# A change to a kernel

A Trainium2 kernel in Tile. Each change is traced through the code before it is run; then its result is given, and at the end why.

## The inputs

From the reference program:

~~~python
D_MODEL = 1024
BATCH = 1
SEQ = 512
DEPTH = 1
N_HEADS_A = 8
HEAD_DIM = 64
WIDTH_A = N_HEADS_A * HEAD_DIM
KV_RANK = 128
IDX_HEADS = 8
IDX_DIM = 64
TOPK_MAX = 256
N_HEADS_B = 8
WIDTH_B = N_HEADS_B * HEAD_DIM
BLOCK_Q = 128
N_BUCKETS = 32
MAX_EXACT = N_BUCKETS // 2
MAX_DISTANCE = 128
ATTN_SCALE = HEAD_DIM ** -0.5
IDX_SCALE = (IDX_HEADS ** -0.5) * (IDX_DIM ** -0.5)
N_GROUPS = 4
EXPERTS_PER_GROUP = 8
N_EXPERTS = N_GROUPS * EXPERTS_PER_GROUP
D_EXPERT = 256
TOP_K_INNER = 2
PLE_DIM = 256
EPS = 1e-6
_COLS = [
    ("q_a", WIDTH_A),
    ("c_kv", KV_RANK),
    ("q_idx", IDX_HEADS * IDX_DIM),
    ("k_idx", IDX_DIM),
    ("w_idx", IDX_HEADS),
    ("qkv_b", 3 * WIDTH_B),
    ("gate_a", D_MODEL),
    ("gate_b", D_MODEL),
]
IN_COLS = sum(c for _, c in _COLS)
kernel_name = "hybrid_dsa_stickbreak_hmoe_block"
_drawn_inputs = setup_inputs
def setup_inputs(seed: int = 0) -> dict:
    key = jax.random.key(seed)
    ks = jax.random.split(key, 24)
    f32 = jnp.float32
    def nrm(k, shape, fan_in):
        return jax.random.normal(k, shape, f32) * (fan_in ** -0.5)
    def gain(k, shape):
        return 1.0 + 0.05 * jax.random.normal(k, shape, f32)
    return {
        "x": jax.random.normal(ks[0], (BATCH, SEQ, D_MODEL), f32),
        "p": jax.random.normal(ks[1], (DEPTH, BATCH, SEQ, PLE_DIM), f32),
        "attn_norm": gain(ks[2], (DEPTH, D_MODEL)),
        "w_in": nrm(ks[3], (DEPTH, D_MODEL, IN_COLS), D_MODEL),
        "kv_norm": gain(ks[4], (DEPTH, KV_RANK)),
        "w_uk": nrm(ks[5], (DEPTH, N_HEADS_A, KV_RANK, HEAD_DIM), KV_RANK),
        "w_uv": nrm(ks[6], (DEPTH, N_HEADS_A, KV_RANK, HEAD_DIM), KV_RANK),
        "rel_bias": 0.5 * jax.random.normal(ks[7], (N_BUCKETS, N_HEADS_A), f32),
        "w_branch_a": nrm(ks[8], (DEPTH, WIDTH_A, D_MODEL), WIDTH_A),
        "w_branch_b": nrm(ks[9], (DEPTH, WIDTH_B, D_MODEL), WIDTH_B),
        "w_out": nrm(ks[10], (DEPTH, D_MODEL, D_MODEL), D_MODEL),
        "ffn_norm": gain(ks[11], (DEPTH, D_MODEL)),
        "w_r1": nrm(ks[12], (DEPTH, D_MODEL, N_GROUPS), D_MODEL),
        "b_r1": 0.01 * jax.random.normal(ks[13], (DEPTH, N_GROUPS), f32),
        "w_r2": nrm(ks[14], (DEPTH, N_GROUPS, D_MODEL, EXPERTS_PER_GROUP), D_MODEL),
        "b_r2": 0.01 * jax.random.normal(ks[15], (DEPTH, N_GROUPS, EXPERTS_PER_GROUP), f32),
        "w_gate": nrm(ks[16], (DEPTH, N_EXPERTS, D_MODEL, D_EXPERT), D_MODEL),
        "w_up": nrm(ks[17], (DEPTH, N_EXPERTS, D_MODEL, D_EXPERT), D_MODEL),
        "w_down": nrm(ks[18], (DEPTH, N_EXPERTS, D_EXPERT, D_MODEL), D_EXPERT),
        "ple_norm": gain(ks[19], (DEPTH, D_MODEL)),
        "w_ple_gate": nrm(ks[20], (DEPTH, D_MODEL, D_MODEL), D_MODEL),
        "w_ple": nrm(ks[21], (DEPTH, PLE_DIM, D_MODEL), PLE_DIM),
        "final_norm": gain(ks[22], (D_MODEL,)),
    }
def setup_inputs(seed=0):
    import zlib
    import numpy as np
    out = dict(_drawn_inputs(seed))
    spreads = {}
    factors = {'kv_norm': 3.131, 'b_r1': 8.0, 'b_r2': 6.96, 'ple_norm': 18.36}
    for name, (base, spread) in spreads.items():
        noise = np.random.default_rng([zlib.crc32(name.encode()), seed]).standard_normal(out[name].shape)
        drawn = base * np.exp(spread * noise) if base else spread * noise
        out[name] = jnp.asarray(drawn.astype(out[name].dtype))
    for name, factor in factors.items():
        out[name] = (out[name] * factor).astype(out[name].dtype)
    return out
~~~

## The kernel

This version passes the check below. Parts that the changes do not touch are left out, as marked.

~~~python
import math
from contextlib import ExitStack
import numpy as np
import concourse.bass as bass
import concourse.tile as tile
from concourse import mybir
from concourse._compat import with_exitstack
F32 = mybir.dt.float32
F32R = mybir.dt.float32r
I32 = mybir.dt.int32
AF = mybir.ActivationFunctionType
ALU = mybir.AluOpType
AX = mybir.AxisListType
PSUM = bass.MemoryType.PSUM
DRAM = bass.MemoryType.DRAM
P = 128
S = 512
D = 1024
NT = S // P
KD = D // P
H = 8
HD = 64
EPS = 1e-6
NEG = -1.0e30
MASKED = -3.0e38
TAKEN = -3.4e38
N_SEL = 128
C_QA, C_CKV, C_QI, C_KI, C_WI = 0, 512, 640, 1152, 1216
C_QB, C_KB, C_VB, C_GA = 1224, 1736, 2248, 2760
def host_consts():
    c = np.zeros((P, 1280), np.float32)
    i = np.arange(P)
    c[:, 0:128] = np.eye(P)
    c[:, 128:256] = -(i[:, None] >= i[None, :]).astype(np.float32)
    c[:, 256:384] = (i[:, None] < i[None, :]).astype(np.float32)
    c[:, 384:896] = np.arange(512)[None, :]
    d = np.maximum(255 - np.arange(384), 0)
    big = 16 + np.floor(np.log(np.maximum(d, 1) / 16.0) / math.log(8.0) * 16 + 1e-9).astype(np.int64)
    bucket = np.where(d < 16, d, np.minimum(big, 31))
    c[:32, 896:1280] = (np.arange(32)[:, None] == bucket[None, :])
    return c
@with_exitstack
def hybrid_layer_kernel(ctx: ExitStack, tc: tile.TileContext, x, p, attn_norm, w_in, kv_norm, w_uk, w_uv,
# ... lines 44 to 46 left out
    cp = ctx.enter_context(tc.tile_pool(name="const", bufs=1))
    ps = ctx.enter_context(tc.tile_pool(name="ps", bufs=1, space=PSUM))
    dr = ctx.enter_context(tc.tile_pool(name="dr", bufs=1, space=DRAM))
    turn = {"pj": 0, "at": 0, "aa": 0}
    def bank(i, name):
        return ps.tile([P, S], F32, tag=f"bank{i}", bufs=1, name=name)
    def rotate(key, first, n, name):
        turn[key] += 1
        return bank(first + turn[key] % n, name)
    def pj(name):
        return rotate("pj", 0, 2, name)
    def at(name):
        return rotate("at", 2, 5, name)
    def aa(name):
        return rotate("aa", 5, 2, name)
    def ov(name):
        return bank(7, name)
    def mm3(o, lhs, rhs, first=True, last=True):
        nc.tensor.matmul(o, lhs[0], rhs[0], start=first, stop=False)
        nc.tensor.matmul(o, lhs[0], rhs[1], start=False, stop=False)
        nc.tensor.matmul(o, lhs[1], rhs[0], start=False, stop=last)
    V = nc.vector
    def pin(made):
        traced = list(nc.cur_bb.bb.instructions)
        at_ = next(i for i in reversed(range(len(traced))) if traced[i] is made.ins)
        prev = next((i for i in reversed(traced[:at_]) if i.engine == made.ins.engine
                     and not isinstance(i, mybir.InstRegisterMove)), None)
        if prev is not None:
            tc.add_manual_dep(made.ins, prev.name,
                              mybir.DependencyInfo(mybir.DependencyClass.NoSync, mybir.DependencyReason.DATA))
        return made
    nc.scalar.preload_act_table_set("natural_log_exp_and_others")
    xin = tc.alloc_tile_pool(name="xin", bufs=4, side="right")
    xs = []
    for t in range(NT):
        xt = xin.tile([P, D], F32, name="xt")
        nc.sync.dma_start(xt, x[0, t * P:(t + 1) * P, :])
        xs.append(xt)
    cst_sb = cp.tile([P, 640], F32, name="cst_sb")
    nc.scalar.dma_start(cst_sb[:, 0:128], cst[:, 0:128])
    norms = cp.tile([32, P], F32, name="norms")
# ... lines 88 to 95 left out
    relb = cp.tile([32, H], F32, name="relb")
    negones = cp.tile([P, P], F32R, name="negones")
    V.memset(negones.bitcast(F32), -1.0)
    mhalf = cp.tile([P, 1], F32, name="mhalf")
    V.memset(mhalf, -0.5)
    gains = cp.tile([P, 32], F32, name="gains")
    negtri, strict_r, ones_r = [cp.tile([P, P], F32R, name=n) for n in ("negtri", "strict_r", "ones_r")]
    V.memset(ones_r.bitcast(F32), 1.0)
    def rstd_of(ss, dst, n, hold=lambda made: made):
        hold(V.tensor_scalar(dst, ss, 1.0 / n, EPS, op0=ALU.mult, op1=ALU.add))
        hold(nc.gpsimd.tensor_tensor(dst, dst, mhalf.to_broadcast([P, dst.shape[1]]), op=ALU.pow))
    def split(hi, lo, raw, on="act", gain=None, hold=lambda made: made):
        if on == "pool":
            hold(nc.gpsimd.tensor_scalar(hi, raw, 1.0 if gain is None else gain, 1.0, op0=ALU.mult, op1=ALU.mult))
        else:
            hold(nc.scalar.activation(hi, raw, AF.Copy, scale=1.0 if gain is None else gain))
        if gain is None:
            hold(V.tensor_sub(lo, raw, hi.bitcast(F32)))
        else:
            hold(V.scalar_tensor_tensor(lo, raw, gain, hi.bitcast(F32), op0=ALU.mult, op1=ALU.subtract))
    res = tc.alloc_tile_pool(name="res", bufs=1, reuse_waits="tile")
    prj = tc.alloc_tile_pool(name="prj", bufs=1, reuse_waits="tile")
    wpool = tc.alloc_tile_pool(name="wpool", bufs=1, reuse_waits="tile")
    AHEAD = 1
    def w_in_cols(c0, n=P, k0=0, nk=KD):
        return [(0, nk * n, dict(k=nk), w_in[0, k0 * P:(k0 + nk) * P, c0:c0 + n].rearrange("(k p) c -> p k c", p=P))]
# ... lines 122 to 124 left out
    FILLS = ([("kb", 0), ("qb", 0)] + [("v", i) for i in range(4)] + [("kb", 1), ("qb", 1), ("ckv", 0),
# ... lines 126 to 139 left out
        for b, src in ((1, w_branch_b), (0, w_branch_a)):
            plan["br", b, c] = [(0, 1024, dict(k=4), src[0, :, c * 256:(c + 1) * 256].rearrange("(k p) c -> p k c", p=P))]
    for nh in range(2):
# ... lines 143 to 149 left out
    def w_load():
        key = w_keys[w_pos[0]]
        w_pos[0] += 1
        raw = wpool.tile([P, 1024], F32, tag="wraw", bufs=3, name="wraw")
        for lo_, hi_, kw, src in plan[key]:
            nc.sync.dma_start(raw[:, lo_:hi_].rearrange("p (k c) -> p k c", **kw), src)
        w_raw[key] = raw
    def w_split():
# ... lines 158 to 161 left out
        raw = w_raw.pop(key)
        n = plan[key][-1][1]
        if key[0] == "wo" and key[1] == 1:
            both = res.tile([P, 2, 1024], F32R, tag="o", bufs=4, name="wo1")
            hi, lo = both[:, 0, :], both[:, 1, :]
        else:
            hi = wpool.tile([P, 1024], F32R, tag="whi", bufs=2, name="whi")
            lo = wpool.tile([P, 1024], F32R, tag="wlo", bufs=2, name="wlo")
        split(hi[:, :n], lo[:, :n], raw[:, :n], on="pool", **(dict(hold=pin) if w_pos[1] <= 2 else {}))
        w_ready[key] = (hi[:, :n], lo[:, :n])
    def take(key, k=KD, ahead=AHEAD):
        want = w_keys.index(key)
        while w_pos[1] <= min(want + ahead, len(w_keys) - 1):
            w_split()
        return [a.rearrange("p (k c) -> p k c", k=k) for a in w_ready.pop(key)]
    os_ = [[res.tile([P, 4, S], F32R, tag="o", bufs=4, name=f"o{b}_{c}") for c in ("hi", "lo")] for b in "ab"]
    hT = [prj.tile([P, KD, S], F32R, tag="hT", bufs=2, name="hT_" + c) for c in ("hi", "lo")]
    gate_d = dr.tile([16, P, S], F32, name="gate_d")
# ... lines 180 to 182 left out
    ss = cp.tile([P, 4], F32, name="ss1")
    for t in range(NT):
        xt = xs[t]
        junk = xin.tile([P, D], F32, tag="junk", name="junk", bufs=1)
# ... lines 187 to 196 left out
    def turn_x(t, k):
        nc.tensor.transpose(tps[k][:, t * P:(t + 1) * P], xs[t][:, k * P:(k + 1) * P], ident)
# ... lines 199 to 202 left out
    def split_x(k):
        turn_x(NT - 1, k)
        split(hT[0][:, k, :], hT[1][:, k, :], tps[k], gain=gains[:, k:k + 1], hold=pin)
    def key_index(k):
        mm3(kp[:72], [w[:, k, :] for w in wki], [a[:, k, :] for a in hT], first=k == 0, last=k == KD - 1)
# ... lines 208 to 220 left out
    def proj_fm(key, dst, t0=0):
        w = take(key)
        for k in range(KD):
            mm3(dst[:, t0:], (w[0][:, k, :], w[1][:, k, :]), (hT[0][:, k, t0:], hT[1][:, k, t0:]),
                first=k == 0, last=k == KD - 1)
    att = tc.alloc_tile_pool(name="att", bufs=1)
    TMP, TMH = 18, 6
    def tmp(name, dt=F32):
        return att.tile([P, S], dt, tag="tmp", bufs=TMP, name=name)
    def tmpw(m, name, dt=F32):
        if m <= 256:
            return att.tile([P, 256], dt, tag="tmh", bufs=TMH, name=name)
        return tmp(name, dt)
    def stack_q(src, r0, t0=0):
        q = att.tile([P, S], F32R, tag="qs", bufs=4, name="qs")
        o0 = 64 - r0
        nc.scalar.activation(q[r0:r0 + 64, t0:], src[r0:r0 + 64, t0:], AF.Copy)
        V.tensor_sub(q[o0:o0 + 64, t0:], src[r0:r0 + 64, t0:], q[r0:r0 + 64, t0:].bitcast(F32))
        return q
    def stack_k(src, r0):
        k = att.tile([P, 2, S], F32R, tag="ks", bufs=3, name="ks")
        o0 = 64 - r0
        nc.scalar.activation(k[r0:r0 + 64, 0], src[r0:r0 + 64], AF.Copy)
        nc.scalar.activation(k[o0:o0 + 64, 0], src[r0:r0 + 64], AF.Copy)
        V.tensor_sub(k[r0:r0 + 64, 1], src[r0:r0 + 64], k[r0:r0 + 64, 0].bitcast(F32))
        V.tensor_sub(k[o0:o0 + 64, 1], src[r0:r0 + 64], k[r0:r0 + 64, 0].bitcast(F32))
        return k
# ... lines 248 to 256 left out
    widx = att.tile([P, NT, H], F32, name="widx")
    work = {qb: att.tile([P, (qb + 1) * P], F32, name=f"work{qb}") for qb in range(4)}
    def idx_proj(c):
        qp = pj("qidx_ps")
        proj_fm(("qi", c), qp, P)
        return [stack_q(qp, 64 * hh, P) for hh in range(2)]
# ... lines 263 to 278 left out
    def f_t5():
        relw = tmpw(P, "relw")[:32, :P]
        V.tensor_copy(relw.rearrange("b (r h) -> b r h", h=H), relb[:, None, :].to_broadcast([32, P // H, H]))
        rv = pj("rv_ps")
        nc.tensor.matmul(rv[:, :384], relw, onehot[:32, :384], start=True, stop=True)
        rvs = tmp("rvs")
        V.tensor_copy(rvs[:, :384], rv[:, :384])
        rv_d = late["rv_d"] = dr.tile([P * H, 384], F32, name="rv_d")
        nc.sync.dma_start(rv_d.rearrange("(i q) m -> q i m", q=P), rvs[:, None, :384].to_broadcast([P, H, 384]))
    def f_t5_load():
        rv_d = late["rv_d"]
        t5 = late["t5"] = att.tile([P, H, 256], F32, name="t5")
        nc.sync.dma_start(t5, bass.AP(tensor=rv_d.tensor, offset=rv_d.offset + 127,
                                      ap=[[H * 384 - 1, P], [384, H], [1, 256]]))
    def index_weights():
        wp = pj("widx_ps")
        for t in range(NT):
            nc.tensor.transpose(wp[:, t * H:(t + 1) * H], widxT[64:72, t * P:(t + 1) * P], ident[64:72, 64:72])
        V.tensor_scalar(widx.rearrange("p t h -> p (t h)"), wp[:, :NT * H], (H ** -0.5) * (HD ** -0.5), None, op0=ALU.mult)
# ... lines 298 to 307 left out
    def topk_rounds():
        for qb in range(1, 4):
# ... lines 310 to 313 left out
            for i in range(N_SEL // 8):
                top8 = att.tile([P, 8], F32, tag="top8", name="top8", bufs=2)
# ... lines 316 to 321 left out
    def run_rounds(n):
        for _ in range(n):
            next(rounds, None)
    heads = {}
    def fill(f):
        kind, i = f
        if kind in ("kb", "qb", "qa"):
# ... lines 329 to 331 left out
            t = att.tile([P, S], F32, tag=tag, bufs=3 if kind == "kb" else 4, name=tag)
            nc.scalar.activation(t, pp, AF.Copy, scale=sc)
            heads[f] = t
        elif kind == "v":
            c, kh = i // 2, i % 2
            if i == 0:
                late["vb"] = att.tile([P, NT, S], F32, tag="v", bufs=2, name="vb")
# ... lines 339 to 360 left out
        elif kind == "uv":
            uhi, ulo = take(f, 2)
            uk = late["uk"] = att.tile([P, 2, S], F32R, name="uk")
            V.tensor_copy(uk[:, 0], uhi[:, 0])
            V.tensor_copy(uk[:, 1], ulo[:, 0])
            va = late["va"] = att.tile([P, NT, S], F32, tag="v", bufs=2, name="va")
# ... lines 367 to 376 left out
    def ckv_norm():
        sps = pj("css_ps")
        for t in range(NT):
            nc.tensor.matmul(sps[:, t:t + 1], late["sq"][:, t * P:(t + 1) * P], ones_r.bitcast(F32)[:, 0:1], start=True, stop=True)
        rc = late["rc"] = att.tile([P, NT], F32, name="rc")
        rstd_of(sps[:, :NT], rc, P)
    def ckv_scale():
        rbp = pj("rb_ps")
        for t in range(NT):
            nc.tensor.transpose(rbp[:, t * P:(t + 1) * P], late["rc"][:, t:t + 1].to_broadcast([P, P]), ident)
        cT = late["cT"]
        V.tensor_mul(cT, cT, rbp)
        late["cs"] = [tmp("cs", F32R) for _ in range(2)]
        split(late["cs"][0], late["cs"][1], cT)
    def evac_o(b, pr, o_ps):
        split(os_[b][0][:, pr, :], os_[b][1][:, pr, :], o_ps)
    BANK = {0: (0, 0), 1: (1, 0), 2: (2, 0), 3: (1, 384)}
    WID = {0: 512, 1: 512, 2: 256}
    ORDER = ((1, (1, 3)), (2, (2,)), (0, (0,)))
    hb = {}
    def strict_causal(t, b):
        if b == 1:
            ap = t.rearrange("p (a c) -> p a c", c=P)[:, 0:4:3, :]
            pat = [[0, 2], [1, P]]
        else:
            ap, pat = t[:, :P], [[1, P]]
        nc.gpsimd.affine_select(ap, ap, pattern=pat, compare_op=ALU.is_gt, fill=0.0, base=0, channel_multiplier=-1)
    def b_stack(h):
        hb[h] = {"qk": (stack_q(heads["qb", h // 2], 64 * (h % 2)), stack_k(heads["kb", h // 2], 64 * (h % 2)))}
# ... lines 406 to 420 left out
        for b, _ in ORDER:
            nc.scalar.activation(ts[b], ts[b], AF.Exp, scale=-1.0)
        for b, _ in ORDER:
# ... lines 424 to 426 left out
        for b, _ in ORDER:
# ... lines 428 to 449 left out
    def b_out(pr):
        o_ps = pj("ob_ps")
        for j in range(4):
            b, c0 = BANK[j]
            for hh in range(2):
                h = 2 * pr + hh
                nc.tensor.matmul(o_ps[64 * hh:64 * hh + 64, j * P:], late["vb"][:, j, h * HD:(h + 1) * HD],
                                 hb[h]["av"][b][:, c0:c0 + (4 - j) * P], start=j == 0, stop=j == 3)
        evac_o(1, pr, o_ps)
    ua = {}
    sa = {}
    def a_stack(pr):
        ka = pj("ka_ps")
        uk = late["uk"]
        mm3(ka, [uk[:, i, pr * P:(pr + 1) * P] for i in range(2)], late["cs"])
        sa[pr] = ([stack_q(heads["qa", pr], 64 * hh) for hh in range(2)], [stack_k(ka, 64 * hh) for hh in range(2)])
# ... lines 466 to 478 left out
    def a_logits(u):
# ... lines 480 to 482 left out
        for hh in range(2):
# ... lines 484 to 489 left out
            st = att.tile([P, 4], F32, tag="st", bufs=4, name="st")
# ... lines 491 to 525 left out
    NF = len(FILLS)
    ZF = [3, 6, 10, 14, 18, 22, 25, 29]
    SF, UA = [z + 3 for z in ZF], [17 + u for u in range(16)]
    at_fill = {}
    def when(i, fn, *a):
        at_fill.setdefault(i, []).append((fn, a))
# ... lines 532 to 551 left out
    for i in range(max(at_fill) + 1):
# ... lines 553 to 560 left out
        if i == 0:
            idx_score(3, idx_last)
        run_rounds(48 if i + 2 >= UA[0] else (3, 3, 3, 3, 4)[i % 5])
    att.release()
    br = tc.alloc_tile_pool(name="br", bufs=1, reuse_waits="tile")
    xp = tc.alloc_tile_pool(name="xp", bufs=1, side="right", reuse_waits="tile")
    x2 = xp.tile([P, NT, D], F32, name="x2")
    mwa = tc.alloc_tile_pool(name="mwa", bufs=1, side="right", reuse_waits="tile")
    NA, NC, NB = 2, 2, 3
    G, E = 4, 8
    NE, NPR = G * E, G * E // 2
    slots = {"a": (mwa, NA, "mw"), "p": (mwa, 1, "pw"), "e": (mwa, 1, "pe")}
    wq = {}
    NU = 3 * NPR
    loaded = [0]
    only_b = []
    def slot(which, dt, name):
        pool, n, tag = slots[which]
        return pool.tile([P, 2, 2048], dt, tag=tag, bufs=n, name=name)
    def next_slot(n):
        if only_b:
            return "cb"[n % (NC + NB) >= NC]
        return "acb"[sum(n % (NA + NC + NB) >= m for m in (NA, NA + NC))]
    queue = []
    DEPTH = 3
    def queue_load(dma):
        if len(queue) >= DEPTH:
            tc.add_manual_dep(dma.ins, queue[-DEPTH].ins.name,
                              mybir.DependencyInfo(mybir.DependencyClass.Sync, mybir.DependencyReason.DATA))
        queue.append(dma)
    def load_experts(upto, after=()):
        while loaded[0] < min(upto, NU):
            n = loaded[0]
            i, u = n // 3, n % 3
            w_ = wq[i, u] = slot(next_slot(n), F32, "ew")
            for j in range(2):
                if u < 2:
                    src = (w_gate, w_up)[j][0, 2 * i:2 * i + 2].rearrange("e (p k) f -> p e (k f)", k=KD)
                    load = nc.sync.dma_start(w_[:, j, :].rearrange("p (e c) -> p e c", e=2), src[:, :, u * D:(u + 1) * D])
                else:
                    load = nc.sync.dma_start(w_[:, j, :], w_down[0, 2 * i + j].rearrange("(p k) f -> p (k f)", k=2))
                queue_load(load)
                for a in after:
                    tc.add_manual_dep(load.ins, a.ins.name,
                                      mybir.DependencyInfo(mybir.DependencyClass.Sync, mybir.DependencyReason.DATA))
            loaded[0] += 1
    ple = {}
    def ple_load():
        both = slot("p", F32, "wpe")
        ple["w"] = both[:, 0, :].rearrange("p (k d) -> p k d", k=2)
        queue_load(nc.sync.dma_start(ple["w"], w_ple[0].rearrange("(k p) d -> p k d", p=P)))
        ple["p"] = both[:, 1, :D].rearrange("p (t c) -> p t c", t=NT)
        ple["pT"] = both[:, 1, D:].rearrange("p (k t) -> p k t", k=2)
        queue_load(nc.sync.dma_start(ple["p"], p[0, 0].rearrange("(t p) c -> p t c", p=P)))
        ple["pe"] = slot("e", F32, "pe").rearrange("p a (b d) -> p (a b) d", b=2)
    def ple_turn():
        for k in range(2):
            tp = at("pT_ps2")
            for t in range(NT):
                nc.tensor.transpose(tp[:, t * P:(t + 1) * P], ple["p"][:, t, k * P:(k + 1) * P], ident)
            nc.scalar.activation(ple["pT"][:, k, :], tp, AF.Copy)
    def ple_part(t, nh):
        pp = at("pe_ps")
        for k in range(2):
            nc.tensor.matmul(pp, ple["pT"][:, k, t * P:(t + 1) * P], ple["w"][:, k, nh * S:(nh + 1) * S],
                             start=k == 0, stop=k == 1)
        nc.scalar.activation(ple["pe"][:, t, nh * S:(nh + 1) * S], pp, AF.Copy)
    mh, ml = [prj.tile([P, KD, S], F32R, tag="hT", bufs=2, name=n) for n in ("mh", "ml")]
    sgs = {}
    def load_gates(m):
        for b in range(2):
            sgs[b, m] = br.tile([P, S], F32, tag="sg", bufs=6, name="sg")
            nc.sync.dma_start(sgs[b, m], gate_d[8 * b + m])
# ... lines 634 to 656 left out
    gpm = cp.tile([P, KD], F32, name="gpm")
    nc.scalar.dma_start(gpm, ffn_norm[0].rearrange("(p k) -> p k", k=KD))
    wr = xp.tile([P, KD, 36], F32, name="wr")
# ... lines 660 to 662 left out
    rb = cp.tile([P, 36], F32, name="rb")
    nc.scalar.dma_start(rb[:, 0:4], b_r1.to_broadcast([P, 4]))
    nc.scalar.dma_start(rb[:, 4:36], b_r2[0].rearrange("g e -> (g e)")[None, :].to_broadcast([P, 32]))
    h2_d = dr.tile([S, D], F32, name="h2_d")
    ssh = cp.tile([P, 2, NT], F32, name="ssh")
    h2t = {}
    def add_x2(acc, t, nh):
        xd = x2[:, t, nh * S:(nh + 1) * S]
        V.tensor_add(xd, acc, xd)
        nc.scalar.activation(acc, xd, AF.Square, accum_out=ssh[:, nh, t:t + 1])
    def norm_h2(t):
        s2 = ssh[:, 1, t:t + 1]
        V.tensor_add(s2, ssh[:, 0, t:t + 1], s2)
        rstd_of(s2, s2, D)
        h2 = xp.tile([P, D], F32, tag="xg", bufs=2, name="h2")
        V.tensor_scalar(h2, x2[:, t, :], s2, None, op0=ALU.mult)
        nc.sync.dma_start(h2_d[t * P:(t + 1) * P, :], h2)
    def turn_x2(t, nh):
        x2T = xp.tile([P, 4, P], F32, tag="xT", bufs=4, name="x2T")
        tp = at("x2T_ps")
        for k in range(4):
            nc.tensor.transpose(tp[:, k * P:(k + 1) * P], x2[:, t, (4 * nh + k) * P:(4 * nh + k + 1) * P], ident)
        flat = x2T.rearrange("p k t -> p (k t)")
        nc.scalar.activation(flat[:, :256], tp[:, :256], AF.Copy)
        V.tensor_copy(flat[:, 256:], tp[:, 256:])
        h2t[t, nh] = x2T
    def logits(t, nh):
        for k in range(4):
            nc.tensor.matmul(lgp[:, t * 36:(t + 1) * 36], h2t[t, nh][:, k, :], wr[:, 4 * nh + k, :],
                             start=t == 0 and nh == 0 and k == 0, stop=t == NT - 1 and nh == 1 and k == 3,
                             skip_group_check=True)
        if nh:
            V.scalar_tensor_tensor(lg[:, t, :], lgp[:, t * 36:(t + 1) * 36], ssh[:, 1, t:t + 1], rb, op0=ALU.mult,
                                   op1=ALU.add)
# ... lines 697 to 713 left out
    mwc = tc.alloc_tile_pool(name="mwc", bufs=1, side="right", reuse_waits="tile")
# ... lines 715 to 717 left out
    lg = cp.tile([P, NT, 36], F32, name="lg")
# ... lines 719 to 740 left out
    mo = tc.alloc_tile_pool(name="mo", bufs=1, reuse_waits="tile")
    mwb = tc.alloc_tile_pool(name="mwb", bufs=1, reuse_waits="tile")
# ... lines 743 to 745 left out
    def sm(*shape):
        small[0] += 1
        return mo.tile([P, *shape], F32, name=f"sm{small[0]}")
    gl = lg[:, :, 0:G]
    el = lg[:, :, G:].rearrange("p t (g e) -> p t g e", g=G)
    iom = {n: cp.tile([P, n], F32, name=f"iom{n}") for n in (G, E)}
    for n in (G, E):
        pin(V.tensor_scalar(iom[n], iota_f[:, :n], float(-n), None, op0=ALU.add))
    tok = cp.tile([P, 2, NT], F32, name="tok")
    nc.gpsimd.iota(tok, pattern=[[0, 2], [P, NT]], base=1, channel_multiplier=1, allow_small_or_imprecise_dtypes=True)
    def bc(a, n):
        return a[:, :, None].to_broadcast([P, a.shape[1], n])
    def first_max(src, n, oh):
        mx, ix = sm(NT), sm(NT)
        V.tensor_reduce(mx, src, axis=AX.X, op=ALU.max)
        V.tensor_tensor(oh, src, bc(mx, n), op=ALU.is_equal)
        io = iom[n][:, None, :].to_broadcast([P, NT, n])
        V.tensor_tensor(oh, oh, io, op=ALU.mult)
        V.tensor_reduce(ix, oh, axis=AX.X, op=ALU.min)
        V.tensor_tensor(oh, io, bc(ix, n), op=ALU.is_equal)
        return mx
# ... lines 767 to 770 left out
    V.tensor_tensor(es4, el, gohb, op=ALU.mult)
# ... lines 772 to 776 left out
    CAP = 64
# ... lines 778 to 781 left out
    hits = mo.tile([P, NT, NE], F32R, name="hits")
# ... lines 783 to 793 left out
    V.tensor_reduce(oh16, ev, axis=AX.X, op=ALU.add)
# ... lines 795 to 799 left out
    V.scalar_tensor_tensor(pos, par, float(CAP), r, op0=ALU.mult, op1=ALU.add)
    V.tensor_scalar(ov_, r, float(CAP), None, op0=ALU.is_ge)
    V.scalar_tensor_tensor(pos, ov_, 1000.0, pos, op0=ALU.mult, op1=ALU.add)
    ge, gs_, pg = sm(NT, G), sm(NT), sm(NT)
    V.tensor_tensor(ge, gl, bc(gmx, G), op=ALU.subtract)
    nc.scalar.activation(ge, ge, AF.Exp)
    V.tensor_reduce(gs_, ge, axis=AX.X, op=ALU.add)
# ... lines 807 to 815 left out
    vtok = mo.tile([P, 2 * NT, NPR], F32R, name="vtok")
# ... lines 817 to 821 left out
    for j in range(2 * NT):
        if j % 4 == 0:
            hot4 = mo.tile([P, 4, P], F32R, tag="y", bufs=4, name="hot4")
# ... lines 825 to 831 left out
    trow = mo.tile([P, NPR], I32, name="trow")
# ... lines 833 to 836 left out
    for i in range(2):
        g_ = xp.tile([P, D], F32, tag="xg", bufs=2, name=f"xg{i}")
# ... lines 839 to 845 left out
    cnti = mo.tile([P, 1], I32, name="cnti")
# ... lines 847 to 853 left out
    def pair_in(i):
        g_ = xg[i % 2]
        st_[i] = {}
        st_[i]["in"] = nc.gpsimd.indirect_dma_start(out=g_, out_offset=None, in_=h2_d,
                                     in_offset=bass.IndirectOffsetOnAxis(ap=trow[:, i:i + 1], axis=0),
                                     bounds_check=S - 1, oob_is_err=False)
        gk = g_.rearrange("s (p k) -> s k p", k=KD)
        xT = []
        for half in range(2):
            xT.append(xp.tile([P, 4, P], F32, tag="xT", bufs=4, name="xT"))
            tp = at("xg_ps")
            for k in range(4):
                nc.tensor.transpose(tp[:, k * P:(k + 1) * P], gk[:, 4 * half + k, :], ident)
            for k in range(4):
                kk = 4 * half + k
                nc.scalar.activation(xT[half][:, k, :], tp[:, k * P:(k + 1) * P], AF.Copy, scale=gpm[:, kk:kk + 1])
        hT_ = mo.tile([P, S], F32R, tag="hotT", bufs=2, name="hotT")
        V.tensor_scalar(hT_, iota_t, tokf[:, i:i + 1], None, op0=ALU.is_equal)
        st_[i].update(xT=xT, hot=hT_, y={})
    def pair_gu(i):
        xT = st_[i]["xT"]
        gu_ps = pj("gu_ps")
        for k in range(KD):
            for e in range(2):
                nc.tensor.matmul(gu_ps[64 * e:64 * e + 64, :], xT[k // 4][:, k % 4, 64 * e:64 * e + 64],
                                 wq[i, k // 4][:, :, e * D + (k % 4) * 256:e * D + (k % 4 + 1) * 256], start=k == 0, stop=k == KD - 1)
        hid = mo.tile([P, 256], F32, tag="hid", bufs=2, name="hid")
        nc.scalar.activation(hid, gu_ps[:, :256], AF.Silu)
        V.tensor_mul(hid, hid, gu_ps[:, 256:])
        st_[i]["hid"] = hid
    def pair_hid(i):
        hk = st_[i]["hid"].rearrange("s (p k) -> s k p", k=2)
        tp = pj("hid_ps")
        for k in range(2):
            nc.tensor.transpose(tp[:, k * P:(k + 1) * P], hk[:, k, :], ident)
        hidT = mo.tile([P, 2, P], F32, tag="hidT", bufs=2, name="hidT")
        V.tensor_copy(hidT.rearrange("p k t -> p (k t)"), tp[:, :256])
        st_[i]["hidT"] = hidT
    def pair_down(i):
        hidT = st_[i]["hidT"]
        w = tab[:, 1, i:i + 1]
        for nh in range(2):
            yp = at("yp")
            for k in range(2):
                for e in range(2):
                    nc.tensor.matmul(yp[64 * e:64 * e + 64, :], hidT[:, k, 64 * e:64 * e + 64],
                                     wq[i, 2][:, e, k * D + nh * S:k * D + (nh + 1) * S], start=k == 0, stop=k == 1)
            y = [mo.tile([P, S], F32R, tag="y", bufs=4, name="y" + c) for c in "hl"]
            split(y[0], y[1], yp, gain=w)
            st_[i]["y"][nh] = y
    def pair_out(i, nh, ts=range(NT)):
        yh, yl = st_[i]["y"][nh]
        hT_ = st_[i]["hot"]
        for t in ts:
            cp_ = at("cmb_ps")
            nc.tensor.matmul(cp_, hT_[:, t * P:(t + 1) * P], yh, start=True, stop=False)
            nc.tensor.matmul(cp_, hT_[:, t * P:(t + 1) * P], yl, start=False, stop=True)
            xd = x2[:, t, nh * S:(nh + 1) * S]
            V.tensor_add(xd, cp_, xd)
    def overflow():
        most = nc.values_load(cnti[0:1, 0:1], min_val=0, max_val=2 * S)
        with tc.If(most > CAP):
            comb = sm(NT, NE)
            V.tensor_tensor(comb, Es[:, 0], bc(over[:, 0], NE), op=ALU.mult)
            rest = t1[:, 0].rearrange("p (t e) -> p t e", e=NE)
            V.tensor_tensor(rest, Es[:, 1], bc(over[:, 1], NE), op=ALU.mult)
            V.tensor_add(comb, comb, rest)
            hT2 = slot("a", F32, "hT2").rearrange("p a (k t) -> p (a k) t", t=S)
            hr = slot("a", F32, "hr")
            wd_ = hr[:, 0, :].rearrange("p (k d) -> p k d", k=2)
            fh = hr[:, 1, D:].rearrange("p (f s) -> p f s", f=2)
            for t in range(NT):
                hr_ = hr[:, 1, :D]
                nc.sync.dma_start(hr_, h2_d[t * P:(t + 1) * P, :])
                hrk = hr_.rearrange("s (p k) -> s k p", k=KD)
                for k in range(KD):
                    tp = at("of_ps")
                    nc.tensor.transpose(tp[:, :P], hrk[:, k, :], ident)
                    V.tensor_scalar(hT2[:, k, t * P:(t + 1) * P], tp[:, :P], gpm[:, k:k + 1], None,
                                    op0=ALU.mult)
            fw2 = slot("p", F32, "fw")
            fw = [fw2[:, b, :].rearrange("p (k f) -> p k f", k=KD) for b in range(2)]
            with tc.For_i(0, NE, 1) as ei:
                for w_, src in zip(fw, (w_gate, w_up)):
                    nc.sync.dma_start(w_, src[0, bass.ds(ei, 1)].rearrange("o (p k) f -> p (o k) f", k=KD))
                nc.sync.dma_start(wd_, w_down[0, bass.ds(ei, 1)].rearrange("o (k p) f -> p (o k) f", p=P))
                for f in range(2):
                    pp = [pj("ofg"), pj("ofu")]
                    for b in range(2):
                        for k in range(KD):
                            nc.tensor.matmul(pp[b], fw[b][:, k, f * P:(f + 1) * P], hT2[:, k, :],
                                             start=k == 0, stop=k == KD - 1)
                    nc.scalar.activation(fh[:, f, :], pp[0], AF.Silu)
                    V.tensor_mul(fh[:, f, :], fh[:, f, :], pp[1])
                for t in range(NT):
                    for nh in range(2):
                        yp = ov("ofy")
                        for k in range(2):
                            nc.tensor.matmul(yp, fh[:, k, t * P:(t + 1) * P], wd_[:, k, nh * S:(nh + 1) * S],
                                             start=k == 0, stop=k == 1)
                        xd = x2[:, t, nh * S:(nh + 1) * S]
                        V.scalar_tensor_tensor(xd, yp, comb[:, t, 0:1], xd, op0=ALU.mult, op1=ALU.add)
                V.tensor_copy(rest[:, :, :NE - 1], comb[:, :, 1:])
                V.tensor_copy(comb[:, :, :NE - 1], rest[:, :, :NE - 1])
    wpg = {}
    graw = {}
    def load_wpg(nh):
        graw[nh] = slot("a" if nh else "p", F32, "wgraw").rearrange("p a (k c) -> p (a k) c", c=S)
        for j in range(2):
            queue_load(nc.sync.dma_start(graw[nh][:, 4 * j:4 * j + 4, :],
                                         w_ple_gate[0, 4 * j * P:4 * (j + 1) * P, nh * S:(nh + 1) * S]
                                         .rearrange("(k p) c -> p k c", p=P)))
    def split_wpg(nh, j, where):
        unit = slot(where, F32R, "wpg")
        for k in range(4 * j, 4 * j + 4):
            hi, lo = [unit[:, i, (k % 4) * S:(k % 4 + 1) * S] for i in range(2)]
            raw, g = graw[nh][:, k, :], gains[:, 8 + k:9 + k]
            if nh == 0:
                nc.scalar.activation(hi, raw, AF.Copy, scale=g)
                pin(V.scalar_tensor_tensor(lo, raw, g, hi.bitcast(F32), op0=ALU.mult, op1=ALU.subtract))
            else:
                nc.gpsimd.tensor_scalar(raw, raw, g, 1.0, op0=ALU.mult, op1=ALU.mult)
                nc.scalar.activation(hi, raw, AF.Copy)
                nc.gpsimd.tensor_tensor(lo, raw, hi.bitcast(F32), op=ALU.subtract)
            wpg[k, nh] = (hi, lo)
    ss3 = sm(5, NT)
    h3t = {}
    def turn_h3(t):
        xt = x2[:, t, :]
        if t % 2 == 0:
            ple["h3T"] = slot("c", F32R, "h3T")
        hs = h3t[t] = ple["h3T"][:, t % 2, :].rearrange("p (a k t) -> p a k t", a=2, k=KD)
        for half in range(2):
            tp = at("h3_ps")
            for k in range(4):
                kk = 4 * half + k
                nc.tensor.transpose(tp[:, k * P:(k + 1) * P], xt[:, kk * P:(kk + 1) * P], ident)
            hi, lo = [hs[:, i, 4 * half:4 * half + 4, :].rearrange("p k t -> p (k t)") for i in range(2)]
            nc.scalar.activation(hi, tp, AF.Copy)
            pin(V.tensor_sub(lo, tp, hi.bitcast(F32)))
        s3 = ss3[:, 0, t:t + 1]
        junk = xp.tile([P, D], F32, tag="xg", bufs=2, name="junk3")
        nc.scalar.activation(junk, xt, AF.Square, accum_out=s3)
        rstd_of(s3, s3, D)
    ready = []
    def finish():
        t = ready.pop(0)
        cuts = (slice(0, S), slice(S, S + 256), slice(S + 256, D)) if t == NT - 1 else (slice(0, S), slice(S, D))
        xt, s3 = x2[:, t, :], ss3[:, 1, t:t + 1]
        for n, c in enumerate(cuts):
            if n == 2:
                pin(V.scalar_tensor_tensor(xt[:, c], xt[:, c], s3, fin[:, c], op0=ALU.mult, op1=ALU.mult))
            elif n:
                pin(V.tensor_scalar(xt[:, c], xt[:, c], s3, None, op0=ALU.mult))
            else:
                nc.scalar.activation(xt[:, c], xt[:, c], AF.Copy, scale=s3)
            nc.sync.dma_start(out[0, t * P:(t + 1) * P, c], xt[:, c])
    def gate_x3(t, nh):
        xt = x2[:, t, :]
        s3 = ss3[:, 1, t:t + 1]
        last_ = t == NT - 1 and nh
        for n, w in ((0, 256), (256, 256)) if last_ else ((0, S),):
            c = slice(nh * S + n, nh * S + n + w)
            gp = pj("pg_ps")[:, :w]
            for k in range(KD):
                mm3(gp, [h3t[t][:, i, k, :] for i in range(2)], [a[:, n:n + w] for a in wpg[k, nh]], first=k == 0,
                    last=k == KD - 1)
            y = xp.tile([P, S], F32, tag="xT", bufs=4, name="sg3")[:, :w]
            nc.scalar.activation(y, gp, AF.Sigmoid, scale=ss3[:, 0, t:t + 1])
            pin(V.tensor_mul(y, y, ple["pe"][:, t, c]))
            pin(V.tensor_add(xt[:, c], xt[:, c], y))
            part = ss3[:, 2, t:t + 1] if nh or n else s3
            if n:
                pin(V.tensor_tensor_reduce(out=y, in0=xt[:, c], in1=xt[:, c], scale=1.0, scalar=0.0, op0=ALU.mult,
                                           op1=ALU.add, accum_out=part))
            else:
                nc.scalar.activation(y, xt[:, c], AF.Square, accum_out=part)
                nc.gpsimd.tensor_tensor(xt[:, c], xt[:, c], fin[:, c], op=ALU.mult)
            if ready:
                finish()
            if nh == 0 or last_ and n == 0:
                V.tensor_scalar(s3, s3 if nh == 0 else part, 1.0 / D, EPS if nh == 0 else s3, op0=ALU.mult, op1=ALU.add)
        if nh:
            pin(V.tensor_scalar(s3, part, 1.0 / D, s3, op0=ALU.mult, op1=ALU.add))
            nc.gpsimd.tensor_tensor(s3, s3, mhalf, op=ALU.pow)
            ready.append(t)
    LATE = NPR - 8
    pair_in(0)
    load_experts(NA + NC + NB, [st_[0]["in"]])
    for i in range(NPR):
        if i == LATE:
            only_b.append(1)
        if i == 11:
            overflow()
        load_experts(3 * i + NA + NC + NB + 3)
        if i == 13:
            load_wpg(0)
        if i == NPR - 1:
            load_wpg(1)
        pair_gu(i)
        if i + 1 < NPR:
            pair_in(i + 1)
        if i:
            pair_out(i - 1, 0)
        pair_hid(i)
        if i:
            pair_out(i - 1, 1)
        pair_down(i)
    fin = xp.tile([P, D], F32, tag="xg", bufs=2, name="fin")
    queue_load(nc.sync.dma_start(fin, final_norm[None, :].to_broadcast([P, D])))
    last = NPR - 1
    split_wpg(0, 0, "b")
    pair_out(last, 0, (0, 1))
    pair_out(last, 1, (0, 1))
    split_wpg(0, 1, "b")
    turn_h3(0)
    pair_out(last, 0, (2,))
    pair_out(last, 1, (2,))
    turn_h3(1)
    pair_out(last, 0, (3,))
    pair_out(last, 1, (3,))
    split_wpg(1, 0, "b")
    split_wpg(1, 1, "a")
    for nh in range(2):
        for t in range(NT):
            gate_x3(t, nh)
# ... lines 1080 to 1082 left out
    mwb.release()
    mo.release()
    mwc.release()
    mwa.release()
    xp.release()
_INS = ["x", "p", "attn_norm", "w_in", "kv_norm", "w_uk", "w_uv", "rel_bias", "w_branch_a", "w_branch_b", "w_out",
        "ffn_norm", "w_r1", "b_r1", "w_r2", "b_r2", "w_gate", "w_up", "w_down", "ple_norm", "w_ple_gate", "w_ple",
        "final_norm"]
_OUTS = [((1, 512, 1024), "float32")]
def kernel(**inputs):
    import numpy as _np
    import concourse.bacc as _bacc
    import concourse.tile as _tile
    from concourse import mybir as _mybir
    from concourse.bass_utils import run_bass_kernel_spmd as _run
    nc = _bacc.Bacc("TRN2", target_bir_lowering=False, num_devices=1)
    arrays, args = {}, []
    for name in _INS + ["consts"]:
        a = host_consts() if name == "consts" else _np.ascontiguousarray(inputs[name])
        arrays[f"in_{name}_dram"] = a
        args.append(nc.dram_tensor(f"in_{name}_dram", a.shape, _mybir.dt.from_np(a.dtype), kind="ExternalInput").ap())
    for i, (shape, dtype) in enumerate(_OUTS):
        dt = _mybir.dt.from_np(_np.dtype(dtype))
        args.append(nc.dram_tensor(f"out_{i}_dram", shape, dt, kind="ExternalOutput").ap())
    with _tile.TileContext(nc) as tc:
        hybrid_layer_kernel(tc, *args)
    r = _run(nc, [arrays], core_ids=[0])
    got = tuple(r.results[0][f"out_{i}_dram"] for i in range(len(_OUTS)))
    return got[0]
~~~

## The check

Each version is built for the chip and then run in the instruction-level simulator with its race detector on. The run must end, and the outputs must be finite and agree with the reference within bounds. A version can fail by a data race, a semaphore race, a deadlock, NaN or inf, wrong values, a read of memory that it has not written, or a refusal by the build. The simulator fills memory that was never written with NaN and refuses most reads of bytes that still belong to an earlier tile. Tile gives a tile its slot at its first write; tiles of one tag take their slots in the order in which the code first writes them, while other ready work may be reordered; a deadlock over slots is found when the kernel is built.

## Change 1, to the kernel above

~~~diff
--- before.py
+++ after.py
@@ -573,13 +573,10 @@
     wq = {}
     NU = 3 * NPR
     loaded = [0]
-    only_b = []
     def slot(which, dt, name):
         pool, n, tag = slots[which]
         return pool.tile([P, 2, 2048], dt, tag=tag, bufs=n, name=name)
     def next_slot(n):
-        if only_b:
-            return "cb"[n % (NC + NB) >= NC]
         return "acb"[sum(n % (NA + NC + NB) >= m for m in (NA, NA + NC))]
     queue = []
     DEPTH = 3
@@ -889,10 +886,10 @@
         hidT = mo.tile([P, 2, P], F32, tag="hidT", bufs=2, name="hidT")
         V.tensor_copy(hidT.rearrange("p k t -> p (k t)"), tp[:, :256])
         st_[i]["hidT"] = hidT
-    def pair_down(i):
+    def pair_down(i, halves=(0, 1)):
         hidT = st_[i]["hidT"]
         w = tab[:, 1, i:i + 1]
-        for nh in range(2):
+        for nh in halves:
             yp = at("yp")
             for k in range(2):
                 for e in range(2):
@@ -918,47 +915,45 @@
             rest = t1[:, 0].rearrange("p (t e) -> p t e", e=NE)
             V.tensor_tensor(rest, Es[:, 1], bc(over[:, 1], NE), op=ALU.mult)
             V.tensor_add(comb, comb, rest)
-            hT2 = slot("a", F32, "hT2").rearrange("p a (k t) -> p (a k) t", t=S)
-            hr = slot("a", F32, "hr")
-            wd_ = hr[:, 0, :].rearrange("p (k d) -> p k d", k=2)
-            fh = hr[:, 1, D:].rearrange("p (f s) -> p f s", f=2)
+            work_ = slot("c", F32, "of").rearrange("p a (b c) -> p (a b) c", c=D)
+            hT2, fw = work_[:, 0, :].rearrange("p (k t) -> p k t", k=KD), work_[:, 1:3, :]
+            wd_ = work_[:, 3, :]
+            fws = [fw[:, b, :].rearrange("p (k f) -> p k f", k=KD) for b in range(2)]
             for t in range(NT):
-                hr_ = hr[:, 1, :D]
+                hr_ = fw[:, 0, :]
                 nc.sync.dma_start(hr_, h2_d[t * P:(t + 1) * P, :])
                 hrk = hr_.rearrange("s (p k) -> s k p", k=KD)
                 for k in range(KD):
                     tp = at("of_ps")
                     nc.tensor.transpose(tp[:, :P], hrk[:, k, :], ident)
-                    V.tensor_scalar(hT2[:, k, t * P:(t + 1) * P], tp[:, :P], gpm[:, k:k + 1], None,
-                                    op0=ALU.mult)
-            fw2 = slot("p", F32, "fw")
-            fw = [fw2[:, b, :].rearrange("p (k f) -> p k f", k=KD) for b in range(2)]
-            with tc.For_i(0, NE, 1) as ei:
-                for w_, src in zip(fw, (w_gate, w_up)):
-                    nc.sync.dma_start(w_, src[0, bass.ds(ei, 1)].rearrange("o (p k) f -> p (o k) f", k=KD))
-                nc.sync.dma_start(wd_, w_down[0, bass.ds(ei, 1)].rearrange("o (k p) f -> p (o k) f", p=P))
-                for f in range(2):
-                    pp = [pj("ofg"), pj("ofu")]
-                    for b in range(2):
-                        for k in range(KD):
-                            nc.tensor.matmul(pp[b], fw[b][:, k, f * P:(f + 1) * P], hT2[:, k, :],
-                                             start=k == 0, stop=k == KD - 1)
-                    nc.scalar.activation(fh[:, f, :], pp[0], AF.Silu)
-                    V.tensor_mul(fh[:, f, :], fh[:, f, :], pp[1])
-                for t in range(NT):
+                    V.tensor_scalar(hT2[:, k, :], tp[:, :P], gpm[:, k:k + 1], None, op0=ALU.mult)
+                with tc.For_i(0, NE, 1) as ei:
+                    yps = [at("ofy") for _ in range(2)]
+                    for f in range(2):
+                        for w_, src in zip(fws, (w_gate, w_up)):
+                            nc.sync.dma_start(w_, src[0, bass.ds(ei, 1)].rearrange("o (p k) f -> p (o k) f", k=KD)
+                                              [:, :, f * P:(f + 1) * P])
+                        nc.sync.dma_start(wd_, w_down[0, bass.ds(ei, 1)].rearrange("o (k p) d -> p (o k) d", p=P)[:, f, :])
+                        pp = [pj("ofg"), pj("ofu")]
+                        for b in range(2):
+                            for k in range(KD):
+                                nc.tensor.matmul(pp[b][:, :P], fws[b][:, k, :], hT2[:, k, :],
+                                                 start=k == 0, stop=k == KD - 1)
+                        fh = mo.tile([P, 2, P], F32, tag="hidT", bufs=2, name="fh")[:, 0, :]
+                        nc.scalar.activation(fh, pp[0][:, :P], AF.Silu)
+                        V.tensor_mul(fh, fh, pp[1][:, :P])
+                        for nh in range(2):
+                            nc.tensor.matmul(yps[nh], fh, wd_[:, nh * S:(nh + 1) * S], start=f == 0, stop=f == 1)
                     for nh in range(2):
-                        yp = ov("ofy")
-                        for k in range(2):
-                            nc.tensor.matmul(yp, fh[:, k, t * P:(t + 1) * P], wd_[:, k, nh * S:(nh + 1) * S],
-                                             start=k == 0, stop=k == 1)
                         xd = x2[:, t, nh * S:(nh + 1) * S]
-                        V.scalar_tensor_tensor(xd, yp, comb[:, t, 0:1], xd, op0=ALU.mult, op1=ALU.add)
-                V.tensor_copy(rest[:, :, :NE - 1], comb[:, :, 1:])
-                V.tensor_copy(comb[:, :, :NE - 1], rest[:, :, :NE - 1])
+                        V.scalar_tensor_tensor(xd, yps[nh], comb[:, t, 0:1], xd, op0=ALU.mult, op1=ALU.add)
+                    V.tensor_copy(rest[:, :, :NE - 1], comb[:, :, 1:])
+                    V.tensor_copy(rest[:, :, NE - 1:], comb[:, :, :1])
+                    V.tensor_copy(comb, rest)
     wpg = {}
     graw = {}
     def load_wpg(nh):
-        graw[nh] = slot("a" if nh else "p", F32, "wgraw").rearrange("p a (k c) -> p (a k) c", c=S)
+        graw[nh] = slot("pa"[nh], F32, "wgraw").rearrange("p a (k c) -> p (a k) c", c=S)
         for j in range(2):
             queue_load(nc.sync.dma_start(graw[nh][:, 4 * j:4 * j + 4, :],
                                          w_ple_gate[0, 4 * j * P:4 * (j + 1) * P, nh * S:(nh + 1) * S]
@@ -968,13 +963,9 @@
         for k in range(4 * j, 4 * j + 4):
             hi, lo = [unit[:, i, (k % 4) * S:(k % 4 + 1) * S] for i in range(2)]
             raw, g = graw[nh][:, k, :], gains[:, 8 + k:9 + k]
-            if nh == 0:
-                nc.scalar.activation(hi, raw, AF.Copy, scale=g)
-                pin(V.scalar_tensor_tensor(lo, raw, g, hi.bitcast(F32), op0=ALU.mult, op1=ALU.subtract))
-            else:
-                nc.gpsimd.tensor_scalar(raw, raw, g, 1.0, op0=ALU.mult, op1=ALU.mult)
-                nc.scalar.activation(hi, raw, AF.Copy)
-                nc.gpsimd.tensor_tensor(lo, raw, hi.bitcast(F32), op=ALU.subtract)
+            nc.gpsimd.tensor_scalar(raw, raw, g, 1.0, op0=ALU.mult, op1=ALU.mult)
+            nc.scalar.activation(hi, raw, AF.Copy)
+            nc.gpsimd.tensor_tensor(lo, raw, hi.bitcast(F32), op=ALU.subtract)
             wpg[k, nh] = (hi, lo)
     ss3 = sm(5, NT)
     h3t = {}
@@ -1037,43 +1028,46 @@
             pin(V.tensor_scalar(s3, part, 1.0 / D, s3, op0=ALU.mult, op1=ALU.add))
             nc.gpsimd.tensor_tensor(s3, s3, mhalf, op=ALU.pow)
             ready.append(t)
-    LATE = NPR - 8
+    last = NPR - 1
     pair_in(0)
     load_experts(NA + NC + NB, [st_[0]["in"]])
     for i in range(NPR):
-        if i == LATE:
-            only_b.append(1)
-        if i == 11:
-            overflow()
+        if i == last - 3:
+            load_wpg(0)
         load_experts(3 * i + NA + NC + NB + 3)
-        if i == 13:
-            load_wpg(0)
-        if i == NPR - 1:
+        if i == last:
             load_wpg(1)
         pair_gu(i)
         if i + 1 < NPR:
             pair_in(i + 1)
+        if i == last - 1:
+            split_wpg(0, 0, "b")
+        if i == last:
+            split_wpg(0, 1, "a")
         if i:
             pair_out(i - 1, 0)
+        if i == last:
+            overflow()
         pair_hid(i)
-        if i:
-            pair_out(i - 1, 1)
-        pair_down(i)
+        if i < last:
+            if i:
+                pair_out(i - 1, 1)
+            pair_down(i)
+    pair_out(last - 1, 1, (0, 1))
+    pair_down(last, (0,))
+    pair_out(last - 1, 1, (2, 3))
+    pair_down(last, (1,))
     fin = xp.tile([P, D], F32, tag="xg", bufs=2, name="fin")
     queue_load(nc.sync.dma_start(fin, final_norm[None, :].to_broadcast([P, D])))
-    last = NPR - 1
-    split_wpg(0, 0, "b")
-    pair_out(last, 0, (0, 1))
+    pair_out(last, 0, (0, 1, 2))
     pair_out(last, 1, (0, 1))
-    split_wpg(0, 1, "b")
     turn_h3(0)
-    pair_out(last, 0, (2,))
     pair_out(last, 1, (2,))
+    pair_out(last, 0, (3,))
     turn_h3(1)
-    pair_out(last, 0, (3,))
     pair_out(last, 1, (3,))
     split_wpg(1, 0, "b")
-    split_wpg(1, 1, "a")
+    split_wpg(1, 1, "p")
     for nh in range(2):
         for t in range(NT):
             gate_x3(t, nh)
~~~

### Trace

1. The hunks, in order.
- H1: `only_b` goes; `next_slot` keeps the 7-cycle over tags a (`mw`, 2 slots), c (NC=2), b (NB=3) for all 48 units.
- H2: `pair_down` takes `halves`; PSUM `at` banks 2 to 6, tag `y` (4 slots).
- H3: `overflow` uses one c tile `work_`, a `For_i` per token tile, `yps` in `at` banks, `fh` in tag `hidT`, and a rotated `comb`.
- H4: `load_wpg` slot written as `"pa"[nh]`, the same mapping as before.
- H5: `split_wpg` uses the GpSimd, ScalarE, GpSimd sequence for both nh.
- H6: `load_wpg(0)` at i=12, `split_wpg(0,0,"b")` at i=14, `split_wpg(0,1,"a")` and `overflow()` at i=15, a reordered tail, `split_wpg(1,1,"p")`.

2. Unit-to-tag map. With n mod 7, 0 and 1 give a, 2 and 3 give c, 4 to 6 give b. Unit n is `wq[n//3, n%3]`; u=0,1 are read by `pair_gu`, u=2 by `pair_down`. Late units: 39, 40, 41 b; 42, 43 a; 44, 45 c; 46, 47 b. Pair 14 is therefore a, a, c and pair 15 is c, b, b. `load_experts(3*i+10)` loads through unit 9 at i=0, 33 at i=8, 45 at i=12 and 47 at i=13. The lines registering tags b and c (715 to 717, 743 to 745) are left out; the counts come from `NA, NC, NB = 2, 2, 3`.

3. Lookahead of ten units on seven slots: can it lock? Unit n takes the place of unit n−7. At i=0, units 7, 8, 9 need 0, 1, 2 released, by `pair_gu(0)` and `pair_down(0)`, whose loads stand earlier on the sync queue. At i=12, unit 45 needs unit 38, read by `pair_down(12)`; unit 38 was loaded earlier. Every wait points to an older unit, so the chain ends.

4. Tag a after unit 43. First-write order: 42, 43, `graw[1]` (DMA at i=15), unit (0,1). Both 42 and 43 are released after `pair_gu(14)`. `graw[1]` takes one slot and holds it until `split_wpg(1,1,"p")` has read it. Unit (0,1) takes the other and holds it through `gate_x3(t,0)`. No later a tile exists, since the overflow left tag a. Two slots, two holders.

5. Tag b after unit 47. Order: 46, 47, unit (0,0), unit (1,0). Units 46 and 47 replace 39 and 40, freed by `pair_gu(13)`. Unit (0,0), written at i=14, needs 41, freed by `pair_down(13)`, which is traced earlier. Unit (1,0) needs 46 or 47, freed by `pair_gu(15)` and `pair_down(last,(1,))`, both traced before it. All satisfiable.

6. Tag p, one slot. Order: `wpe`, `graw[0]` at i=12, unit (1,1). The calls of `ple_load` and `ple_part` are left out. `gate_x3` reads only `ple["pe"]`, tag e. The old code already took p for `fw2` at i=11, earlier than the new i=12, so the new code asks for the slot no sooner than before. `graw[0]` is last read in `split_wpg(0,1,"a")` at i=15, which needs only an a slot freed by `pair_gu(14)`. Unit (1,1) follows and reads `graw[1]`, in tag a, so it does not wait on itself.

7. Tag c and the `If` block: does the block wait on something traced after it? Order: 44, 45, `work_`, then `h3T` twice. Unit 44 is last read by the matmuls of `pair_down(14)`, in iteration 14. Unit 45 is read by `pair_gu(15)`, just before `overflow()`. Both slots are free at the block. `h3T` for t=0 and t=2 then need two slots, and `work_` ends with the block.

8. Other tags inside the block. `hidT` (2 slots): hidT(13) and hidT(14) are both consumed by `pair_down(14)` or earlier; `pair_hid(15)` comes after the block. Two `fh` tiles per trip fit two slots. PSUM: `gu_ps` of pair 15 is read by the Silu and `tensor_mul` inside `pair_gu`, so both `pj` banks are free. The `at` tiles are read within the functions that write them. Each `For_i` body takes two consecutive `at` banks and alternates banks 0 and 1; the second `ofg` waits for the Silu of the first, traced earlier. Among the tiles live across the block are `hid`(15), y(14,1) and hot(14), hot(15); the block allocates none of those tags.

9. Overflow shapes and values. `work_` is [P, 4, 1024]. `hT2` is [P, 8, 128], each `fws[b]` [P, 8, 128], `wd_` [P, 1024]. `hr_` aliases `fws[0]`: the eight transposes read it before the loop's DMA writes the same tile, a dependency Tile tracks. For f=0, `pp` holds hidden units 0 to 127 on partitions and `wd_` holds rows 0 to 127 of `w_down` through `(k p)`; f=1 pairs 128 to 255. The contraction index `(p k)` matches `hrk` and `gpm`. `yps[0]` and `yps[1]` are separate banks, each with `start=f == 0`; the Trainium skill's page "PSUM — Partial Sum Buffer" confines the bit clearing to the bank of the output. Rotation: trip 0 reads expert 0, trip 17 expert 17, trip 31 expert 31, and after 32 rotations `comb` is restored for the next t. `rest` is fully written each trip before `tensor_copy(comb, rest)`.

10. Tag `y` in the tail, four slots. Entering it, y(14,0) was freed by `pair_out(14,0)` and y(14,1) holds two. `pair_down(15,(0,))` takes the free two. `pair_out(14,1,(2,3))` frees y(14,1) before `pair_down(15,(1,))` asks. The count holds at four.

11. Completeness of `x2` before `turn_h3`. Pair 14: nh 0 in the loop, nh 1 over (0,1) and (2,3). Before `turn_h3(0)` and `turn_h3(1)`, pair 15 has nh 0 for t=0,1,2 and nh 1 for t=0,1. Tiles 2 and 3 are complete after `pair_out(last, 1, (3,))`, before the loop whose left-out lines 1080 to 1082 follow `gate_x3`. The overflow adds precede all of them. `fin` takes an `xg` slot after `pair_in(15)`, at the same position as before.

12. H5 for nh=0. GpSimd scales `raw` in place once per k, k=0..3 and k=4..7, each from one call. All operands are SBUF, as GpSimd requires. `hi` is written by ScalarE and `lo = raw - hi`, so hi+lo equals the scaled weight. The Trainium skill's page "GPSIMD Engine Reference" warns that consecutive Pool instructions do not order different cores; here each partition reads its own data, and the ScalarE copy sits between the two. The removed `pin` ordered only VectorE instructions that are gone. Pool neighbours at i=14 are the gather of `pair_in(15)`, traced before and independent.

13. Queue order on sync. For its slot, `load_wpg(0)` at i=12 waits only for `wpe`. The `queue_load` edges point three DMAs back. `graw[1]` waits on `pair_gu(14)`, whose loads are older. No pool grows.

14. Weighing. No slot cycle, unwritten read or index mismatch appeared in tags a, b, c, p, y or hidT. The riskiest new access is `work_ = slot("c", ...)` inside the `If`, closed by `pair_down(14)` and `pair_gu(15)` being traced before `overflow()`. A residual risk is a build-time deadlock from tiles allocated inside four loops nested in the `If`. The version is expected to pass.

Verdict before the run: it passes the check (chance of passing: 66 in 100).

### Result

The version passed the check.

## Why change 1 passed

A near version deadlocked:

~~~text
DeadlockException: Deadlock detected!
Tile fh_6109 (needed by I-6043, BassTileConditionalBlock from kernel.py::912) is waiting for a slot of tag 'hid' of pool 'mo' (bufs=2); only 1 of that tag's slots is held (by hid_5997), but this control-flow block can't start until as many are free as its body uses.
If the tiles on a line above must be live at the same time, raise bufs= for their tag or give some of them another tag.
  line 1100, in kernel: with _tile.TileContext(nc) as tc:
~~~

From that version to this one:

~~~diff
--- before.py
+++ after.py
@@ -887,8 +887,8 @@
         V.tensor_copy(hidT.rearrange("p k t -> p (k t)"), tp[:, :256])
         st_[i]["hidT"] = hidT
-    def pair_down(i):
+    def pair_down(i, halves=(0, 1)):
         hidT = st_[i]["hidT"]
         w = tab[:, 1, i:i + 1]
-        for nh in range(2):
+        for nh in halves:
             yp = at("yp")
             for k in range(2):
@@ -940,5 +940,5 @@
                                 nc.tensor.matmul(pp[b][:, :P], fws[b][:, k, :], hT2[:, k, :],
                                                  start=k == 0, stop=k == KD - 1)
-                        fh = mo.tile([P, 256], F32, tag="hid", bufs=2, name="fh")[:, :P]
+                        fh = mo.tile([P, 2, P], F32, tag="hidT", bufs=2, name="fh")[:, 0, :]
                         nc.scalar.activation(fh, pp[0][:, :P], AF.Silu)
                         V.tensor_mul(fh, fh, pp[1][:, :P])
@@ -1050,16 +1050,17 @@
             overflow()
         pair_hid(i)
-        if i:
-            pair_out(i - 1, 1, range(NT if i < last else 2))
-        pair_down(i)
+        if i < last:
+            if i:
+                pair_out(i - 1, 1)
+            pair_down(i)
+    pair_out(last - 1, 1, (0, 1))
+    pair_down(last, (0,))
+    pair_out(last - 1, 1, (2, 3))
+    pair_down(last, (1,))
     fin = xp.tile([P, D], F32, tag="xg", bufs=2, name="fin")
     queue_load(nc.sync.dma_start(fin, final_norm[None, :].to_broadcast([P, D])))
-    pair_out(last - 1, 1, (2,))
-    pair_out(last, 0, (0,))
-    pair_out(last - 1, 1, (3,))
-    pair_out(last, 0, (1,))
+    pair_out(last, 0, (0, 1, 2))
     pair_out(last, 1, (0, 1))
     turn_h3(0)
-    pair_out(last, 0, (2,))
     pair_out(last, 1, (2,))
     pair_out(last, 0, (3,))
~~~

The weakest place is the tag of `fh` inside the `tc.If` block of `overflow`. The deciding rule comes from the near version's message: the "control-flow block can't start until as many are free as its body uses".

The change moves `overflow()` to `i == last`, between `pair_gu(15)` and `pair_hid(15)`. At that point the `hid` tile of pair 15 has been written, and its last readers are the transposes in `pair_hid`, traced after the block. The near version took `fh` from `tag="hid", bufs=2`. The `For_i` body makes one `fh` for each of `f` = 0 and 1, so it uses two slots, and only one was free. The holder `hid_5997` is likely the tile of pair 15: its release needs `pair_hid(15)`, which stands behind the block that waits for it.

The line that prevents this is `fh = mo.tile([P, 2, P], F32, tag="hidT", bufs=2, name="fh")[:, 0, :]`. The last `hidT` tiles before the block belong to pairs 13 and 14, read by `pair_down(13)` and `pair_down(14)`, both traced before `overflow()`; the tile of pair 15 is first written after it. Both slots can be free. In the kernel before the change `fh` was a view of `hr` in tag a, so `hid` was never asked for inside the block. A chip run is not run.

The trace in hindsight. The forecast was right. Step 8 decided it: both `hidT` slots are free at the block, and `hid`(15) is live across it but not allocated inside. Step 12 holds in "The removed `pin` ordered only VectorE instructions that are gone": each edge held back a removed instruction, the first of each call behind a VectorE instruction that remains and the other three behind another removed one. Steps 2, 6 and 11 rested on left-out lines (tags b and c, the calls of `ple_load`, the later `turn_h3` calls). The pass settles step 14's doubt about a build-time deadlock from tiles in loops nested in the `If`. Whether the branch `most > CAP` executed is not shown, so step 9's values rest on reading.

To carry over. When a `tc.If` block is moved within a pipelined loop or given new tiles, list for each tag it allocates the tiles written before the block and read after it. Where those later reads have to stay behind the block, the slots left over must cover the number of slots of that tag that the body uses.
